# A change to a kernel

A Trainium2 kernel in raw Bass. Each change is traced through the code before it is run; then its result is given, and at the end why.

## The inputs

From the reference program:

~~~python
D_MODEL = 1024
BATCH = 1
SEQ = 1024
DEPTH = 1
CHUNK = 64
D_MIX = D_MODEL
ATTN_WIDTH = D_MIX // 2
HGRN_WIDTH = D_MIX - ATTN_WIDTH
ATTN_HEAD_DIM = 64
ATTN_HEADS = ATTN_WIDTH // ATTN_HEAD_DIM
HGRN_HEAD_DIM = 128
HGRN_HEADS = HGRN_WIDTH // HGRN_HEAD_DIM
LEFT_CHUNKS = 8
BAND = (LEFT_CHUNKS + 1) * CHUNK
REL_CLIP = 128
N_REL = 2 * REL_CLIP + 1
D_FF = 2816
RMS_EPS = 1e-6
PROJ_SIZES = (ATTN_WIDTH, ATTN_WIDTH, ATTN_WIDTH, HGRN_WIDTH, HGRN_WIDTH, HGRN_WIDTH, HGRN_WIDTH)
PROJ_COLS = sum(PROJ_SIZES)
PROJ_SPLITS = tuple(int(v) for v in np.cumsum(PROJ_SIZES)[:-1])
kernel_name = "hybrid_chunk_attn_hgrn2_macaron"
_drawn_inputs = setup_inputs
def setup_inputs(seed: int = 0) -> dict:
    key = jax.random.key(seed)
    ks = jax.random.split(key, 20)
    f32 = jnp.float32
    def w(k, shape, fan_in):
        return jax.random.normal(k, shape, f32) * (fan_in ** -0.5)
    def gain(k, shape):
        return 1.0 + 0.05 * jax.random.normal(k, shape, f32)
    return {
        "x": jax.random.normal(ks[0], (BATCH, SEQ, D_MODEL), f32),
        "ffn1_norm_g": gain(ks[1], (DEPTH, D_MODEL)),
        "ffn1_w_gate": w(ks[2], (DEPTH, D_MODEL, D_FF), D_MODEL),
        "ffn1_w_up": w(ks[3], (DEPTH, D_MODEL, D_FF), D_MODEL),
        "ffn1_w_down": w(ks[4], (DEPTH, D_FF, D_MODEL), D_FF),
        "mix_norm_g": gain(ks[5], (DEPTH, D_MODEL)),
        "w_in": w(ks[6], (DEPTH, D_MODEL, PROJ_COLS), D_MODEL),
        "attn_q_norm_g": gain(ks[7], (DEPTH, ATTN_HEAD_DIM)),
        "attn_k_norm_g": gain(ks[8], (DEPTH, ATTN_HEAD_DIM)),
        "attn_rel_bias": 0.1 * jax.random.normal(ks[9], (DEPTH, ATTN_HEADS, N_REL), f32),
        "hgrn_lower_bounds": 0.1 * jax.random.normal(ks[10], (DEPTH + 1, HGRN_WIDTH), f32),
        "hgrn_out_norm_g": gain(ks[11], (DEPTH, HGRN_HEAD_DIM)),
        "w_out": w(ks[12], (DEPTH, D_MIX, D_MODEL), D_MIX),
        "ffn2_norm_g": gain(ks[13], (DEPTH, D_MODEL)),
        "ffn2_w_gate": w(ks[14], (DEPTH, D_MODEL, D_FF), D_MODEL),
        "ffn2_w_up": w(ks[15], (DEPTH, D_MODEL, D_FF), D_MODEL),
        "ffn2_w_down": w(ks[16], (DEPTH, D_FF, D_MODEL), D_FF),
    }
def setup_inputs(seed=0):
    import zlib
    import numpy as np
    out = dict(_drawn_inputs(seed))
    spreads = {}
    factors = {'attn_q_norm_g': 8.0,
     'attn_k_norm_g': 8.0,
     'attn_rel_bias': 8.0,
     'hgrn_lower_bounds': 8.0,
     'hgrn_out_norm_g': 2.704,
     'ffn2_norm_g': 2.968}
    for name, (base, spread) in spreads.items():
        noise = np.random.default_rng([zlib.crc32(name.encode()), seed]).standard_normal(out[name].shape)
        drawn = base * np.exp(spread * noise) if base else spread * noise
        out[name] = __import__('jax').numpy.asarray(drawn.astype(out[name].dtype))
    for name, factor in factors.items():
        out[name] = (out[name] * factor).astype(out[name].dtype)
    return out
~~~

## The kernel

This version passes the check below. Parts that the changes do not touch are left out, as marked.

~~~python
from contextlib import ExitStack
import numpy as np
import concourse.bass as bass
from concourse import mybir
F32 = mybir.dt.float32
F32R = mybir.dt.float32r
U8 = mybir.dt.uint8
ALU = mybir.AluOpType
ACT = mybir.ActivationFunctionType
AX_X = mybir.AxisListType.X
P = 128
T = 1024
D = 1024
TT = T // P
KT = D // P
HALF = 512
# ... lines 17 to 19 left out
AH = 8
DH = 64
AW = AH * DH
HH = 4
CHUNK = 64
KEY_TILES = 5
BAND = KEY_TILES * P
# ... lines 27 to 30 left out
MASKED = -1.0e30
RING = 4
# ... lines 33 to 44 left out
LEVEL_AT = {2: 0, 3: 1, 5: 2, 6: 3, 8: 4, 9: 5, 10: 6, 12: 7}
TURN_AT, OUTER_AT, READ_AT = 13, 14, 15
LEVELS = 8
FEATURE_ORDER = [(0, 0), (1, 0), (0, 1), (1, 1), (2, 0), (3, 0), (2, 1), (3, 1)]
# ... lines 49 to 59 stand in the diff
    if R == R_FFN2:
        return 4 if t == 7 else 2 * ((t + 1) % 2)
    return 2 * (t % 2)
# ... lines 63 to 69 left out
def build(nc, x, ffn1_norm_g, ffn1_w_gate, ffn1_w_up, ffn1_w_down, mix_norm_g, w_in, attn_q_norm_g,
          attn_k_norm_g, attn_rel_bias, hgrn_lower_bounds, hgrn_out_norm_g, w_out, ffn2_norm_g,
          ffn2_w_gate, ffn2_w_up, ffn2_w_down, identity, masks, out):
    ds = bass.DynSlice
    with ExitStack() as ctx:
        feat = nc.dram_tensor("feat_scratch", [2 * HH * P, T], F32, kind="Internal").ap()
        tok = nc.dram_tensor("tok_scratch", [T, 5, HALF], F32, kind="Internal").ap()
        ro_d = nc.dram_tensor("ro_scratch", [T, HALF], F32, kind="Internal").ap()
        bias_d = nc.dram_tensor("bias_scratch", [AH, P, BAND], F32, kind="Internal").ap()
        ext_d = nc.dram_tensor("ext_scratch", [AH, EXT], F32, kind="Internal").ap()
        def keep(name, shape, dt=F32, where=ctx, side="left"):
            return where.enter_context(nc.sbuf_tensor(name, shape, dt, side=side))
        def sem(name):
            return ctx.enter_context(nc.semaphore(name))
# ... lines 84 to 88 left out
        junk = keep("junk", [P, 1024])
        gain = keep("gain", [P, D])
        ident = keep("ident", [P, P])
# ... lines 92 to 100 left out
        with ExitStack() as c:
            hThi = keep("hThi", [P, KT, T], F32R, c)
            hTlo = keep("hTlo", [P, KT, T], F32R, c)
        with ExitStack() as c:
            vin = keep("v_in", [P, 2, TT, P], where=c)
            qT = keep("qT", [P, 2, T], where=c)
# ... lines 107 to 117 stand in the diff
            sil = keep("sil", [P, 2, HALF], where=c, side="right")
            prod = keep("prod", [P, 2, HALF], where=c, side="right")
        with ExitStack() as c:
            fF = keep("fF", [P, T], where=c, side="right")
            fQ = keep("fQ", [P, T], where=c, side="right")
            hK = keep("hK", [P, T], where=c, side="right")
            hQ = keep("hQ", [P, T], where=c, side="right")
# ... lines 125 to 133 left out
        with ExitStack() as c:
            cat = keep("cat", [P, TT, D], where=c, side="right")
        qin = y[:, 1, :].rearrange("p (t c) -> p t c", t=TT)
        kin = gain[:, :].rearrange("p (t c) -> p t c", t=TT)
        relrow = aT[0:AH, 0:N_REL]
        extrow = kS[0:AH, :, :].rearrange("p a b -> p (a b)")[:, 0:EXT]
        ps = ctx.enter_context(nc.psum_tensor("ps", [P, 8 * HALF], F32))
        def bank(b, n=HALF):
            return ps[:, b * HALF:b * HALF + n]
# ... lines 143 to 168 left out
        proj_done = sem("proj_done")
        proj_evac = sem("proj_evac")
# ... lines 171 to 190 left out
        read_ss = sem("read_ss")
# ... lines 192 to 194 left out
        ro_ready = sem("ro_ready")
        ro_stored = sem("ro_stored")
# ... lines 197 to 199 left out
        bias_stored = sem("bias_stored")
        qk_gain_loaded = sem("qk_gain_loaded")
        qk_gain_ready = sem("qk_gain_ready")
        qk_loaded = [sem(f"{w}_loaded") for w in "qk"]
        av_loaded = [sem(f"av_loaded{p}") for p in range(2)]
        bias_loaded = sem("bias_loaded")
        bias_masked = sem("bias_masked")
        qk_sq = sem("qk_sq")
        qk_ss = sem("qk_ss")
        qk_var = sem("qk_var")
        qk_rstd = sem("qk_rstd")
        qk_normed = sem("qk_normed")
        qk_turned = sem("qk_turned")
        qkT_ready = sem("qkT_ready")
        unit_scores = sem("unit_scores")
        unit_max = sem("unit_max")
        unit_exp = sem("unit_exp")
        unit_turned = sem("unit_turned")
# ... lines 218 to 234 stand in the diff
        def _(sp):
            def piece(n0, adv, src, shape):
                if n0 >= RING:
                    sp.wait_ge(split_lo, n0 - RING + 1 + adv)
                dst = raw[:, n0 % RING, :]
                if shape:
                    dst = dst.rearrange("p (k c) -> p k c", k=shape)
                sp.dma_start(dst, src).then_inc(raw_loaded[n0 % RING], 16)
# ... lines 243 to 277 left out
        def _(pe):
            def three(dst, a, b, first, last):
                (ahi, alo), (bhi, blo) = a, b
                pe.matmul(dst, ahi, bhi, start=first, stop=False)
                pe.matmul(dst, ahi, blo, start=False, stop=False)
                return pe.matmul(dst, alo, bhi, start=False, stop=last)
            def turn_tile(R, t):
# ... lines 285 to 291 stand in the diff
                    q = TT * norm_no(R) + t
                    pe.wait_ge(y_ready, q + 1)
# ... lines 294 to 298 left out
                c0 = turn_bank(R, t) * HALF
                for k in range(KT):
                    mm = pe.transpose(ps[:, c0 + k * P:c0 + (k + 1) * P],
                                      src[:, k * P:(k + 1) * P], ident[:, :])
                mm.then_inc(turned, 1)
# ... lines 304 to 373 left out
            def group(n0, advn, feature, hook):
                base = P_MIX + 4 * n0
                for o in range(8):
                    idx = 8 * n0 + o
                    if idx >= 4:
                        pe.wait_ge(proj_evac, idx - 3 + 8 * advn)
                    else:
                        pe.wait_ge(x_added, A_OUT)
                    if n0 == 0:
                        pe.wait_ge(hT_ready, TT * R_MIX + (4 if o < 2 else 8))
                    for k in range(KT):
                        s = (base + k // 2) % RING
                        if o == 0 and k % 2 == 0:
                            pe.wait_ge(split_lo, base + k // 2 + 1 + 4 * advn)
                        c0 = (k % 2) * HALF
                        if feature:
                            f, h = FEATURE_ORDER[o]
                            a = [w[:, s, c0 + f * P:c0 + (f + 1) * P] for w in (whi, wlo)]
                            b = [v[:, k, h * HALF:(h + 1) * HALF] for v in (hThi, hTlo)]
                        else:
                            a = [v[:, k, o * P:(o + 1) * P] for v in (hThi, hTlo)]
                            b = [w[:, s, c0:c0 + HALF] for w in (whi, wlo)]
                        mm = three(bank(4 + o % 4), a, b, k == 0, k == KT - 1)
                        if o == 7 and k % 2 == 1 and k < KT - 1:
                            mm.then_inc(piece_used, 1)
                        if k == 3:
                            hook(2 * o)
                    mm.then_inc(proj_done, 1)
                    hook(2 * o + 1)
            def hgrn(j):
                def hook(at):
                    if at in LEVEL_AT:
                        L = LEVEL_AT[at]
                        pe.wait_ge(scaled, 9 * j + L + 1)
                        if L == 0:
                            pe.wait_ge(ro_ready, j + 1)
                            for c in range(TT):
                                mm = pe.matmul(ps[:, c * P:(c + 1) * P], hK[:, c * P:(c + 1) * P],
                                               fQ[:, c * P:(c + 1) * P], start=True, stop=True)
                        else:
                            h = 1 << (L - 1)
                            if L >= 3:
                                pe.wait_ge(scores_kept, 8 * j + L - 1)
                            b = 2 + L % 2
                            q = hQ[:, :].rearrange("p (c b two h) -> p c b two h", c=TT, two=2, h=h)
                            for c in range(TT):
                                mm = pe.matmul(
                                    ps[:, b * HALF + c * 64:b * HALF + (c + 1) * 64],
                                    hK[:, c * P:(c + 1) * P], q[:, c, :, 1, :], start=True, stop=True)
                        mm.then_inc(scores_done, 1)
                    elif at == TURN_AT:
                        pe.wait_ge(scaled, 9 * j + 9)
                        for c in range(TT):
                            mm = pe.transpose(ps[:, c * P:(c + 1) * P], hK[:, c * P:(c + 1) * P], ident[:, :])
                        mm.then_inc(k_turned, 1)
                    elif at == OUTER_AT:
                        pe.wait_ge(k_rows, j + 1)
                        pe.wait_ge(v_loaded, 16 * j + 16)
                        pe.wait_ge(scores_kept, 8 * j + 8)
                        for c in range(TT - 1):
                            mm = pe.matmul(ps[:, 2 * HALF + c * P:2 * HALF + (c + 1) * P],
                                           kS[:, c, :], hV[:, c, :], start=True, stop=True)
                        mm.then_inc(outer_done, 1)
                    elif at == READ_AT:
                        pe.wait_ge(state_step, 7 * j + 7)
                        for c in range(TT):
                            dst = ps[:, c * P:(c + 1) * P]
                            mm = pe.matmul(dst, aT[:, c * P:(c + 1) * P], hV[:, c, :],
                                           start=True, stop=(c == 0))
                            if c:
                                mm = pe.matmul(dst, hQ[:, c * P:(c + 1) * P], st[:, c, :],
                                               start=False, stop=True)
                        mm.then_inc(read_done, 1)
                return hook
            def nothing(at):
                return None
            def last_turns(at):
                if at == 1:
                    turn_tile(R_MIX, TT - 2)
                    turn_tile(R_MIX, TT - 1)
            group(0, 0, True, last_turns)
            group(1, 0, True, nothing)
# ... lines 456 to 526 stand in the diff
                for t in range(TT):
                    d = A_OUT + 8 * h + t
# ... lines 529 to 532 left out
                    for k in range(KT):
# ... lines 534 to 536 left out
                        c0 = (k % 2) * HALF
                        mm = three(bank(4 + d % 4), [a[:, k, t * P:(t + 1) * P] for a in (hThi, hTlo)],
                                   [w[:, s, c0:c0 + HALF] for w in (whi, wlo)], k == 0, k == KT - 1)
                        if t == TT - 1 and k % 2 == 1 and k < KT - 1:
                            mm.then_inc(piece_used, 1)
                    mm.then_inc(row_done, 1)
# ... lines 543 to 548 left out
        def _(act):
            def split(n0, adv=0):
                s = n0 % RING
                act.wait_ge(raw_loaded[s], 16 * (n0 // RING + 1) + 4 * adv)
                act.activation(whi[:, s, :], raw[:, s, :], ACT.Copy).then_inc(split_hi, 1)
            def square(R, t):
# ... lines 555 to 557 left out
                elif R == R_MIX:
                    act.wait_ge(x_added, A_FFN1 + ADDS_FFN - 16 + 2 * t + 2)
                else:
                    act.wait_ge(x_added, A_OUT + 8 + t + 1)
# ... lines 562 to 568 stand in the diff
                r = TT * R + t
                act.wait_ge(turned, r + 1)
                c0 = turn_bank(R, t) * HALF
                src = ps[:, c0:c0 + D].rearrange("p (k c) -> p k c", k=KT)
                act.activation(hThi[:, :, t * P:(t + 1) * P], src, ACT.Copy).then_inc(hT_hi_ready, 1)
            def used(group, q, advn=0):
                if q < 3:
                    act.wait_ge(piece_used, 3 * group + q + 1 + 3 * advn)
                elif group < 7:
                    act.wait_ge(proj_done, 8 * group + 8 + 8 * advn)
                else:
                    act.wait_ge(row_done, A_OUT + 8 * (group - 7) + 8)
            def ffn(F, base, adds, tail):
                e_base = 2 * FT * F
                def tile(f0, advf, n0, adv):
                    for h in range(2):
# ... lines 585 to 588 left out
                        act.activation(sil[:, h, :], bank(h), ACT.Silu).then_inc(silu_done, 1)
# ... lines 590 to 635 left out
            def evac(n0, advn, o, func):
                idx = 8 * n0 + o
                act.wait_ge(proj_done, idx + 1 + 8 * advn)
                if idx >= 2:
                    act.wait_ge(proj_stored[o % 2], 16 * (idx // 2) + 64 * advn)
                if func == ACT.Sigmoid:
                    act.activation(stage(o), bank(4 + o % 4), ACT.Sigmoid).then_inc(sig_ready, 1)
                    act.wait_ge(sig_ready, o + 1)
                    f = FEATURE_ORDER[o][0]
                    act.activation(stage(o), stage(o), ACT.Identity, scale=lb[:, 1, f:f + 1],
                                   bias=lb[:, 0, f:f + 1]).then_inc(proj_evac, 1)
                else:
                    act.activation(stage(o), bank(4 + o % 4), func).then_inc(proj_evac, 1)
            def store(n0, advn, o, feature):
                idx = 8 * n0 + o
                act.wait_ge(proj_evac, idx + 1 + 8 * advn)
                if feature:
                    f, h = FEATURE_ORDER[o]
                    row = n0 * HALF + f * P
                    dst = feat[row:row + P, h * HALF:(h + 1) * HALF]
# ... lines 656 to 665 stand in the diff
                       .then_inc(k_rows, 1)
                for q in range(4):
                    used(n0, q, advn)
                    split(P_MIX + 4 * n0 + 4 + q, 4 * advn)
                evac(n0, advn, 7, func)
                store(n0, advn, 7, feature)
# ... lines 672 to 679 stand in the diff
            act.wait_ge(lb_ready, 1)
# ... lines 681 to 725 stand in the diff
                used(7, q)
                split(P_OUT + 4 + q)
# ... lines 728 to 742 left out
        def _(dve):
# ... lines 744 to 843 left out
            dve.tensor_scalar(qkg[:, 0:1], qkg[:, 0:1], DH ** -0.5, None, ALU.mult).then_inc(qk_gain_ready, 1)
            for q in range(4):
                split(P_MIX + 4 + q)
            dve.wait_ge(lb_sig, 1)
            dve.tensor_scalar(lb[:, 1, :], lb[:, 0, :], -1.0, 1.0, ALU.mult, ALU.add).then_inc(lb_ready, 1)
# ... lines 849 to 855 stand in the diff
                    ins.then_inc(hgrn_step, 1)
                    dve.wait_ge(hgrn_step, n[0] + per_head * j)
                def keep_scores(L):
                    if L:
                        dve.wait_ge(mask_set, LEVELS - 1)
                    dve.wait_ge(scores_done, 8 * j + L + 1)
                    if L == 0:
                        dst = aT[:, :].rearrange("p (c t) -> p c t", c=TT)
                        src = ps[:, 0:1024].rearrange("p (c t) -> p c t", c=TT)
                        eye = bass.AP(ident, 0, [list(ident[:, :].ap[0]), [0, TT], [1, P]])
                        dve.tensor_tensor(dst, src, eye, ALU.mult).then_inc(scores_kept, 1)
                        return
                    dve.wait_ge(scores_kept, 8 * j + L)
                    h = 1 << (L - 1)
                    dst = aT[:, :].rearrange("p (b two h) -> p b two h", two=2, h=h)[:, :, 1, :]
                    src = bank(2 + L % 2).rearrange("p (b h) -> p b h", h=h)
                    m = mk[:, (L - 1) * HALF:L * HALF].rearrange("p (b h) -> p b h", h=h)
                    dve.copy_predicated(dst, m, src).then_inc(scores_kept, 1)
                dve.wait_ge(fq_loaded, 32 * j + 32)
                dve.wait_ge(k_turned, j + 1)
                dve.tensor_scalar(hK[:, :], fF[:, :], -1.0, 1.0, ALU.mult, ALU.add).then_inc(scaled, 1)
# ... lines 877 to 879 left out
                dve.nop().then_inc(scaled, 1)
# ... lines 881 to 883 left out
                for L in range(2, LEVELS + 1):
# ... lines 885 to 891 left out
                    dve.wait_ge(scores_done, 8 * j + L)
                    link(dve.tensor_tensor(kk[:, :, 0, :], kk[:, :, 0, :],
                                           tt[:, :, 1:2].to_broadcast([P, nb, s]), ALU.mult))
                    link(dve.tensor_tensor(qq[:, :, 1, :], qq[:, :, 1, :],
                                           tt[:, :, 0:1].to_broadcast([P, nb, s]), ALU.mult))
                    link(dve.tensor_tensor(after, tt[:, :, 0], tt[:, :, 1], ALU.mult))
# ... lines 898 to 903 stand in the diff
                    if c == 0:
                        dve.tensor_copy(st[:, 1, :], kv).then_inc(state_step, 1)
                    else:
                        dve.wait_ge(state_step, 7 * j + c)
                        dve.scalar_tensor_tensor(st[:, c + 1, :], st[:, c, :], before[:, c:c + 1], kv,
                                                 ALU.mult, ALU.add).then_inc(state_step, 1)
# ... lines 910 to 912 left out
                dve.tensor_reduce(sso[:, :], junk[:, :].rearrange("p (c v) -> p c v", c=TT), AX_X,
                                  ALU.add).then_inc(read_ss, 1)
                dve.wait_ge(read_rstd, j + 1)
                dve.wait_ge(gate_gained, j + 1)
                for c in range(TT):
                    last = dve.scalar_tensor_tensor(hG[:, c, :], ps[:, c * P:(c + 1) * P], rso[:, c:c + 1],
                                                    hG[:, c, :], ALU.mult, ALU.mult)
                last.then_inc(ro_ready, 1)
            per_head = 1 + 3 * 7
# ... lines 922 to 985 stand in the diff
                if t == TT - 1:
                    for q in range(4):
                        split(P_OUT + 4 + q)
                add(A_OUT + t, 0, t, 0, 1.0)
# ... lines 990 to 1002 left out
        def _(pool):
            pool.memset(mhalf[:, :], -0.5).then_inc(mhalf_set, 1)
            pool.dma_start(gain[:, :], ffn1_norm_g[0:1, :].to_broadcast([P, D])).then_inc(gain_loaded, 16)
            pool.dma_start(lbs[:, :, :], hgrn_lower_bounds.rearrange("r (h p) -> p r h", p=P),
                           allow_slow_non_contiguous=True).then_inc(lb_loaded, 16)
            pool.dma_start(gn[:, :], hgrn_out_norm_g[0:1, :].to_broadcast([P, P])).then_inc(gn_loaded, 16)
# ... lines 1009 to 1036 left out
            def load_v(j):
                pool.dma_start(hV[:, :, :], tok[:, 0, ds(j * P, P)].rearrange("(t p) c -> p t c", p=P))\
                    .then_inc(v_loaded, 16)
# ... lines 1040 to 1042 left out
            def finish(j):
                pool.wait_ge(gn_loaded, 16)
                pool.wait_ge(g_loaded, 16 * j + 16)
                gb = bass.AP(gn, 0, [list(gn[:, :].ap[0]), [0, TT], [1, P]])
                pool.tensor_tensor(hG[:, :, :], hG[:, :, :], gb, ALU.mult).then_inc(gate_gained, 1)
                pool.wait_ge(read_ss, j + 2)
                pool.nop().then_inc(pool_passed, 1)
                pool.tensor_scalar(rso[:, :], sso[:, :], 1.0 / P, EPS, ALU.mult, ALU.add).then_inc(read_var, 1)
                pool.wait_ge(read_var, j + 1)
                pool.tensor_tensor(rso[:, :], rso[:, :], mhalf[:, 0:TT], ALU.pow).then_inc(read_rstd, 1)
                pool.wait_ge(ro_ready, j + 2)
                pool.dma_start(ro_d[:, ds(j * P, P)].rearrange("(t p) c -> p t c", p=P), hG[:, :, :])\
                    .then_inc(ro_stored, 16)
# ... lines 1056 to 1062 left out
            pool.dma_start(bias_d, skew).then_inc(bias_stored, 16)
# ... lines 1064 to 1069 left out
            with pool.Fori(0, HH - 1) as j:
# ... lines 1071 to 1073 left out
                finish(j)
                pool.wait_ge(read_done, j + 2)
# ... lines 1076 to 1134 stand in the diff
          "attn_q_norm_g", "attn_k_norm_g", "attn_rel_bias", "hgrn_lower_bounds", "hgrn_out_norm_g",
          "w_out", "ffn2_norm_g", "ffn2_w_gate", "ffn2_w_up", "ffn2_w_down"]
# ... lines 1137 to 1149 left out
~~~

## The check

Each version is built for the chip and then run in the instruction-level simulator with its race detector on. The run must end, and the outputs must be finite and agree with the reference within bounds. A version can fail by a data race, a semaphore race, a deadlock, NaN or inf, wrong values, a read of memory that it has not written, or a refusal by the build. The simulator fills memory that was never written with NaN and refuses most reads of bytes that still belong to an earlier tile.

## Change 1, to the kernel above

~~~diff
--- before.py
+++ after.py
@@ -49,11 +49,19 @@
 UNITS = [[(7, 5, 0)], [(6, 5, 0)], [(5, 5, 0)], [(4, 5, 0)],
          [(3, 4, 0), (0, 1, 4 * P)], [(2, 3, 0), (1, 2, 3 * P)]]
 NU = 2 * len(UNITS)
-SQUARE_AT, SUM_AT, NORM_AT, TURN_QK_AT = (2, 3), (4, 5), (6, 7), (8, 10)
+PAIRS = AH // 2
+NV = NU * PAIRS
+SQUARE_AT, SUM_AT, NORM_AT, TURN_QK_AT = (3, 4), (5, 6), (7, 8), (8, 10)
+TURN_OUT_AT = (NU - 1, NU + 2)
 def unit(v):
     return v // NU, v % 2, UNITS[(v % NU) // 2]
 def by_scalar(v):
     return v % 3 == 2
+def extra(v):
+    found = [("qk", v // NU + 1, w) for w in range(2)
+             if v < NV - NU and v % NU == TURN_QK_AT[w]]
+    found += [("out", p, g) for p in range(PAIRS) for g in range(2) if v == NU * p + TURN_OUT_AT[g]]
+    return found[0] if found else None
 def turn_bank(R, t):
     if R == R_FFN1:
         return 2 * (t % 2) + (4 if t >= 4 else 0)
@@ -107,11 +115,12 @@
             kT = keep("kT", [P, 2, T], where=c)
             bias = keep("bias", [P, 2, 2, BAND], where=c)
             S = keep("S", [P, 2, BAND], where=c)
+            outT = keep("outT", [P, 2, T], where=c)
             Pr = keep("Pr", [P, 2, BAND], where=c)
             PT = keep("PT", [P, 2, BAND], where=c)
             nmax = keep("nmax", [P, 2, TT], where=c)
             psumr = keep("psumr", [P, 2, 2, TT], where=c)
-            rcp = keep("rcp", [P, 2, TT], where=c)
+            rcp = keep("rcp", [P, 2, 2, TT], where=c)
         with ExitStack() as c:
             hidhi = keep("hidhi", [P, 2, 2, T], F32R, c, "right")
             hidlo = keep("hidlo", [P, 2, 2, T], F32R, c, "right")
@@ -218,17 +227,21 @@
         PT_by_vector = sem("PT_by_vector")
         PT_by_scalar = sem("PT_by_scalar")
         unit_out = sem("unit_out")
+        outT_ready = sem("outT_ready")
+        out_turned = sem("out_turned")
         rcp_ready = sem("rcp_ready")
         head_out = sem("head_out")
         cat_loaded = sem("cat_loaded")
         dve_passed = sem("dve_passed")
         pool_passed = sem("pool_passed")
         block = ctx.enter_context(nc.Block())
-        def wait_PT(eng, v, i):
+        def wait_PT(eng, v):
             if by_scalar(v):
-                eng.wait_ge(PT_by_scalar, (v + 1) // 3 + 8 * i)
+                eng.wait_ge(PT_by_scalar, (v + 1) // 3)
             else:
-                eng.wait_ge(PT_by_vector, v + 1 - (v + 1) // 3 + 16 * i)
+                eng.wait_ge(PT_by_vector, v + 1 - (v + 1) // 3)
+        def score_bank(v):
+            return 2 * ((v + 1) % 2)
         def norm_no(R):
             return R if R < R_CAT else 2
         @block.sync
@@ -285,7 +298,7 @@
                 r = TT * R + t
                 if R == R_CAT:
                     if t == 0:
-                        pe.wait_ge(head_out, AH)
+                        pe.wait_ge(head_out, 2 * PAIRS)
                         pe.wait_ge(cat_loaded, 16)
                     src = cat[:, t, :]
                 else:
@@ -456,71 +469,96 @@
             group(2, 0, False, nothing)
             pe.nop().then_inc(k_turned, 1)
             pe.nop().then_inc(read_done, 1)
-            with pe.Fori(0, HH) as j:
+            with pe.Fori(0, HH - 1) as j:
                 group(3, j, False, hgrn(j))
-            def turn_qk(pp, w, b, i):
-                pe.wait_ge(qk_normed, 2 * pp + w + 1 + 4 * i)
+            def turn_qk(p, w, b):
+                pe.wait_ge(qk_normed, 2 * p + w + 1)
                 for t in range(TT):
                     mm = pe.transpose(ps[:, b * HALF + t * P:b * HALF + (t + 1) * P],
                                       (qin, kin)[w][:, t, :], ident[:, :])
                 mm.then_inc(qk_turned, 1)
-            def two_pairs(i):
-                def scores(v):
-                    pp, hd, parts = unit(v)
-                    if v >= 2:
-                        pe.wait_ge(unit_max, v - 1 + NU * 2 * i)
-                    if v in (0, NU):
-                        pe.wait_ge(qkT_ready, 2 * pp + 2 + 4 * i)
-                    rows = slice(hd * DH, (hd + 1) * DH)
-                    b = 2 * (v % 2) * HALF
-                    for t, n, c0 in parts:
-                        lo = (t - n + 1) * P
-                        for c, m in ((c0, min(n * P, HALF - c0)), (HALF, c0 + n * P - HALF)):
-                            if c >= c0 and m > 0:
-                                mm = pe.matmul(ps[:, b + c:b + c + m], qT[rows, pp, t * P:(t + 1) * P],
-                                               kT[rows, pp, lo + c - c0:lo + c - c0 + m],
-                                               start=True, stop=True)
-                    mm.then_inc(unit_scores, 1)
-                def turn(v):
-                    pe.wait_ge(unit_exp, v + 1 + NU * 2 * i)
-                    if v >= 1:
-                        wait_PT(pe, v - 1, i)
-                    if v - 1 in TURN_QK_AT:
-                        pe.wait_ge(qkT_ready, TURN_QK_AT.index(v - 1) + 3 + 4 * i)
-                    for c in range(KEY_TILES):
-                        mm = pe.transpose(ps[:, 4 * HALF + c * P:4 * HALF + (c + 1) * P],
-                                          Pr[:, v % 2, c * P:(c + 1) * P], ident[:, :])
-                    mm.then_inc(unit_turned, 1)
-                def values(v):
-                    pp, hd, parts = unit(v)
-                    wait_PT(pe, v, i)
-                    if v in (0, NU):
-                        pe.wait_ge(av_loaded[pp], 16 + 16 * i)
-                    if v in (NU, NU + 1):
-                        pe.wait_ge(head_out, hd + 1 + 4 * i)
-                    for t, n, c0 in parts:
-                        dst = ps[:, (6 + hd) * HALF + t * DH:(6 + hd) * HALF + (t + 1) * DH]
-                        for c in range(n):
-                            mm = pe.matmul(dst, PT[:, v % 2, c0 + c * P:c0 + (c + 1) * P],
-                                           vin[:, pp, t - n + 1 + c, hd * DH:(hd + 1) * DH],
-                                           start=(c == 0), stop=(c == n - 1))
-                    mm.then_inc(unit_out, 1)
-                turn_qk(0, 0, 0, i)
-                turn_qk(0, 1, 2, i)
-                for v in range(2 * NU + 2):
-                    if v < 2 * NU:
-                        scores(v)
-                    if 1 <= v <= 2 * NU:
-                        turn(v - 1)
-                    if v - 1 in TURN_QK_AT:
-                        wait_PT(pe, v - 1, i)
-                        turn_qk(1, TURN_QK_AT.index(v - 1), 4, i)
-                    if v >= 2:
-                        values(v - 2)
-            pe.wait_ge(proj_evac, 56)
-            pe.wait_ge(ro_ready, HH + 1)
-            with pe.Fori(0, 2) as i:
-                two_pairs(i)
+            last_head = hgrn(HH - 1)
+            def last_hook(at):
+                last_head(at)
+                if at == OUTER_AT:
+                    pe.wait_ge(proj_evac, 54)
+                    turn_qk(0, 0, 4)
+                if at == READ_AT:
+                    turn_qk(0, 1, 2)
+            group(3 + HH - 1, 0, False, last_hook)
+            def scores(v):
+                p, hd, parts = unit(v)
+                if v >= 2:
+                    pe.wait_ge(unit_max, v - 1)
+                if v % NU == 0:
+                    pe.wait_ge(qkT_ready, 2 * p + 2)
+                if v == 1:
+                    pe.wait_ge(ro_ready, HH + 1)
+                rows = slice(hd * DH, (hd + 1) * DH)
+                b = score_bank(v) * HALF
+                for t, n, c0 in parts:
+                    lo = (t - n + 1) * P
+                    for c, m in ((c0, min(n * P, HALF - c0)), (HALF, c0 + n * P - HALF)):
+                        if c >= c0 and m > 0:
+                            mm = pe.matmul(ps[:, b + c:b + c + m], qT[rows, p % 2, t * P:(t + 1) * P],
+                                           kT[rows, p % 2, lo + c - c0:lo + c - c0 + m],
+                                           start=True, stop=True)
+                mm.then_inc(unit_scores, 1)
+            def wait_turn_banks(v):
+                what = extra(v - 1)
+                if v == 1:
+                    pe.wait_ge(qkT_ready, 1)
+                elif what is None:
+                    wait_PT(pe, v - 2)
+                elif what[0] == "qk":
+                    pe.wait_ge(qkT_ready, 2 * what[1] + what[2] + 1)
+                else:
+                    pe.wait_ge(head_out, 2 * what[1] + what[2] + 1)
+            def turn(v):
+                pe.wait_ge(unit_exp, v + 1)
+                wait_turn_banks(v + 1)
+                for c in range(KEY_TILES):
+                    mm = pe.transpose(ps[:, 4 * HALF + c * P:4 * HALF + (c + 1) * P],
+                                      Pr[:, v % 2, c * P:(c + 1) * P], ident[:, :])
+                mm.then_inc(unit_turned, 1)
+            def values(v):
+                p, hd, parts = unit(v)
+                wait_PT(pe, v)
+                if v % NU == 0:
+                    pe.wait_ge(av_loaded[p % 2], 16 + 16 * (p // 2))
+                if v >= 2:
+                    pe.wait_ge(outT_ready, v - 1)
+                else:
+                    pe.wait_ge(proj_evac, 56)
+                for q, (t, n, c0) in enumerate(parts):
+                    b = (6 + v % 2) * HALF + q * P
+                    for c in range(n):
+                        mm = pe.matmul(ps[:, b:b + P], vin[:, p % 2, t - n + 1 + c, :],
+                                       PT[:, v % 2, c0 + c * P:c0 + (c + 1) * P],
+                                       start=(c == 0), stop=(c == n - 1))
+                mm.then_inc(unit_out, 1)
+            def turn_out(p, g):
+                pe.wait_ge(outT_ready, NU * p + (NU - 4 if g == 0 else NU))
+                for t in range(4):
+                    c0 = (4 * (1 - g) + t) * P
+                    mm = pe.transpose(ps[:, 4 * HALF + t * P:4 * HALF + (t + 1) * P],
+                                      outT[:, p % 2, c0:c0 + P], ident[:, :])
+                mm.then_inc(out_turned, 1)
+            for v in range(NV + 3):
+                if v < NV:
+                    scores(v)
+                if 1 <= v <= NV:
+                    turn(v - 1)
+                if 2 <= v <= NV + 1:
+                    values(v - 2)
+                what = extra(v)
+                if what is not None:
+                    if v <= NV:
+                        wait_PT(pe, v - 1)
+                    if what[0] == "qk":
+                        turn_qk(what[1], what[2], 4)
+                    else:
+                        turn_out(what[1], what[2])
             turn_tile(R_CAT, 0)
             turn_tile(R_CAT, 1)
             for h in range(2):
@@ -562,7 +600,7 @@
                 if q:
                     act.wait_ge(ss_ready, q)
                 if R == R_FFN2 and t == 0:
-                    act.wait_ge(qk_ss, AH + 1)
+                    act.wait_ge(qk_ss, 2 * PAIRS)
                 act.activation(junk[:, :], xs[:, t, :], ACT.Square,
                                accum_out=ss[:, q:q + 1]).then_inc(ss_ready, 1)
             def hT_hi(R, t):
@@ -656,10 +694,12 @@
                 else:
                     dst = tok[o * P:(o + 1) * P, ds(n0 - 2 + advn, 1), :].rearrange("p a c -> p (a c)")
                 act.dma_start(dst, stage(o)).then_inc(proj_stored[o % 2], 16)
-            def group(n0, advn, func, feature=False, head=None):
+            def group(n0, advn, func, feature=False, head=None, square_at=()):
                 for o in range(7):
                     evac(n0, advn, o, func)
                     store(n0, advn, o, feature)
+                    if o in square_at:
+                        square_qk(0, square_at.index(o))
                 if head is not None:
                     act.wait_ge(k_turned, head + 2)
                     act.activation(kS[:, :, :].rearrange("p a b -> p (a b)"), ps[:, 0:1024], ACT.Copy)\
@@ -672,8 +712,18 @@
                 if head is not None:
                     act.wait_ge(read_done, head + 2)
                     act.wait_ge(read_ss, head + 1)
+                    if square_at:
+                        act.wait_ge(qk_ss, 2)
                     act.wait_ge(ss_ready, 2 * TT)
                     act.activation(junk[:, :], ps[:, 0:1024], ACT.Square).then_inc(read_sq, 1)
+            def square_qk(p, w):
+                act.wait_ge(qk_loaded[w], 16 * p + 16)
+                if p == 0 and w == 0:
+                    act.wait_ge(read_ss, HH)
+                else:
+                    act.wait_ge(qk_ss, 2 * p + w)
+                act.activation(junk[:, :], (qin, kin)[w].rearrange("p a b -> p (a b)"),
+                               ACT.Square).then_inc(qk_sq, 1)
             group(0, 0, ACT.Silu, True)
             act.wait_ge(lb_diff, 1)
             act.activation(lb[:, 0, :], lb[:, 2, :], ACT.Sigmoid).then_inc(lb_sig, 1)
@@ -681,45 +731,52 @@
             group(1, 0, ACT.Sigmoid, True)
             group(2, 0, ACT.Copy)
             group(3, 0, ACT.Silu, head=0)
-            with act.Fori(1, HH) as j:
+            with act.Fori(1, HH - 1) as j:
                 group(3, j, ACT.Copy, head=j)
-            def square_qk(pp, w, i):
-                act.wait_ge(qk_loaded[w], 16 * pp + 16 + 32 * i)
-                act.wait_ge(qk_ss, 2 * pp + w + 1 + 4 * i)
-                act.activation(junk[:, :], (qin, kin)[w].rearrange("p a b -> p (a b)"),
-                               ACT.Square).then_inc(qk_sq, 1)
-            def take_qk(pp, w, b, i):
-                act.wait_ge(qk_turned, 2 * pp + w + 1 + 4 * i)
-                act.activation((qT, kT)[w][:, pp, :], ps[:, b * HALF:b * HALF + T], ACT.Copy,
+            group(3 + HH - 1, 0, ACT.Copy, head=HH - 1, square_at=(2, 4))
+            def take_qk(p, w, b):
+                act.wait_ge(qk_turned, 2 * p + w + 1)
+                act.activation((qT, kT)[w][:, p % 2, :], ps[:, b * HALF:b * HALF + T], ACT.Copy,
                                scale=qkg[:, w:w + 1]).then_inc(qkT_ready, 1)
-            def two_pairs(i):
-                square_qk(0, 0, i)
-                square_qk(0, 1, i)
-                take_qk(0, 0, 0, i)
-                take_qk(0, 1, 2, i)
-                for v in range(2 * NU + 1):
-                    if v < 2 * NU:
-                        pp, hd, parts = unit(v)
-                        act.wait_ge(unit_max, v + 1 + 2 * NU * i)
-                        if v >= 2:
-                            act.wait_ge(unit_turned, v - 1 + 2 * NU * i)
-                        for t, n, c0 in parts:
-                            last = act.activation(Pr[:, v % 2, c0:c0 + n * P], S[:, v % 2, c0:c0 + n * P],
-                                                  ACT.Exp, scale=-1.0, bias=nmax[:, hd, t:t + 1],
-                                                  accum_out=psumr[:, pp, hd, t:t + 1])
-                        last.then_inc(unit_exp, 1)
-                    if v >= 1 and by_scalar(v - 1):
-                        act.wait_ge(unit_turned, v + 2 * NU * i)
-                        if v >= 3:
-                            act.wait_ge(unit_out, v - 2 + 2 * NU * i)
-                        act.activation(PT[:, (v - 1) % 2, :], ps[:, 4 * HALF:4 * HALF + BAND], ACT.Copy)\
-                           .then_inc(PT_by_scalar, 1)
-                    if v in SQUARE_AT:
-                        square_qk(1, SQUARE_AT.index(v), i)
-                    if v - 1 in TURN_QK_AT:
-                        take_qk(1, TURN_QK_AT.index(v - 1), 4, i)
-            with act.Fori(0, 2) as i:
-                two_pairs(i)
+            def keep_out(v):
+                p, hd, parts = unit(v)
+                act.wait_ge(unit_out, v + 1)
+                if p >= 2 and v % NU < 2:
+                    act.wait_ge(out_turned, 2 * (p - 2) + 2)
+                rows = slice(hd * DH, (hd + 1) * DH)
+                for q, (t, n, c0) in enumerate(parts):
+                    b = (6 + v % 2) * HALF + q * P
+                    last = act.activation(outT[rows, p % 2, t * P:(t + 1) * P], ps[rows, b:b + P], ACT.Copy)
+                last.then_inc(outT_ready, 1)
+            act.wait_ge(proj_done, 56)
+            take_qk(0, 0, 4)
+            take_qk(0, 1, 2)
+            for v in range(NV + 2):
+                if v < NV:
+                    p, hd, parts = unit(v)
+                    act.wait_ge(unit_max, v + 1)
+                    if v >= 2:
+                        act.wait_ge(unit_turned, v - 1)
+                    if p >= 2 and v % NU == 0:
+                        act.wait_ge(rcp_ready, 2 * (p - 2) + 2)
+                    for t, n, c0 in parts:
+                        last = act.activation(Pr[:, v % 2, c0:c0 + n * P], S[:, v % 2, c0:c0 + n * P],
+                                              ACT.Exp, scale=-1.0, bias=nmax[:, hd, t:t + 1],
+                                              accum_out=psumr[:, p % 2, hd, t:t + 1])
+                    last.then_inc(unit_exp, 1)
+                if 1 <= v <= NV and by_scalar(v - 1):
+                    act.wait_ge(unit_turned, v)
+                    if v >= 3:
+                        act.wait_ge(unit_out, v - 2)
+                    act.activation(PT[:, (v - 1) % 2, :], ps[:, 4 * HALF:4 * HALF + BAND], ACT.Copy)\
+                       .then_inc(PT_by_scalar, 1)
+                if v >= 2:
+                    keep_out(v - 2)
+                if v < NV - NU and v % NU in SQUARE_AT:
+                    square_qk(v // NU + 1, SQUARE_AT.index(v % NU))
+                what = extra(v)
+                if what is not None and what[0] == "qk":
+                    take_qk(what[1], what[2], 4)
             for t in range(TT):
                 hT_hi(R_CAT, t)
             for q in range(4):
@@ -849,7 +906,7 @@
             for n in (1, 2):
                 for q in range(4):
                     split(P_MIX + 4 * n + 4 + q)
-            def head(j):
+            def head(j, prepare=None):
                 n = [0]
                 def link(ins):
                     n[0] += 1
@@ -898,6 +955,8 @@
                     dve.nop().then_inc(scaled, 1)
                     keep_scores(L - 1)
                     before = after
+                    if prepare and L >= 5:
+                        prepare[L - 5]()
                 dve.wait_ge(outer_done, j + 1)
                 for c in range(TT - 1):
                     kv = ps[:, 2 * HALF + c * P:2 * HALF + (c + 1) * P]
@@ -922,64 +981,60 @@
             dve.wait_ge(ext_stored, 16)
             dve.nop().then_inc(read_ss, 1)
             dve.nop().then_inc(ro_ready, 1)
-            with dve.Fori(0, HH) as j:
+            with dve.Fori(0, HH - 1) as j:
                 head(j)
-            dve.nop().then_inc(qk_ss, 1)
-            def sum_qk(pp, w, i):
-                dve.wait_ge(qk_sq, 2 * pp + w + 1 + 4 * i)
+            def sum_qk(p, w):
+                dve.wait_ge(qk_sq, 2 * p + w + 1)
                 dve.tensor_reduce(ssq[:, w, :], junk[:, :].rearrange("p (g d) -> p g d", d=DH), AX_X,
                                   ALU.add).then_inc(qk_ss, 1)
-            def norm_qk(pp, w, i):
-                dve.wait_ge(qk_rstd, 2 * pp + w + 1 + 4 * i)
+            def norm_qk(p, w):
+                dve.wait_ge(qk_rstd, 2 * p + w + 1)
                 v = (qin, kin)[w].rearrange("p t (h d) -> p (t h) d", d=DH)
                 r = rsq[:, w, :].unsqueeze(2).to_broadcast([P, 16, DH])
                 dve.tensor_tensor(v, v, r, ALU.mult).then_inc(qk_normed, 1)
-            def two_pairs(i):
-                def head_output(pp, hd):
-                    dve.wait_ge(unit_out, NU * pp + NU - 1 + hd + 2 * NU * i)
-                    dve.reciprocal(rcp[:, hd, :], psumr[:, pp, hd, :]).then_inc(rcp_ready, 1)
-                    dve.wait_ge(rcp_ready, 2 * pp + hd + 1 + 4 * i)
-                    dve.tensor_tensor(cat[:, :, ds((4 * i + 2 * pp + hd) * DH, DH)],
-                                      bank(6 + hd).rearrange("p (t d) -> p t d", d=DH),
-                                      rcp[:, hd, :].unsqueeze(2).to_broadcast([P, TT, DH]), ALU.mult)\
-                       .then_inc(head_out, 1)
-                sum_qk(0, 0, i)
-                sum_qk(0, 1, i)
-                norm_qk(0, 0, i)
-                norm_qk(0, 1, i)
-                for v in range(2 * NU + 1):
-                    if v < 2 * NU:
-                        pp, hd, parts = unit(v)
-                        dve.wait_ge(unit_scores, v + 1 + 2 * NU * i)
-                        if v in (0, NU):
-                            dve.wait_ge(bias_masked, 4 * pp + 4 + 8 * i)
-                        if v >= 2:
-                            dve.wait_ge(unit_exp, v - 1 + 2 * NU * i)
-                        dve.nop().then_inc(dve_passed, 1)
-                        for t, n, c0 in parts:
-                            b = 2 * (v % 2) * HALF
-                            last = dve.tensor_tensor_reduce(
-                                S[:, v % 2, c0:c0 + n * P], ps[:, b + c0:b + c0 + n * P],
-                                bias[:, pp, hd, BAND - n * P:BAND], -1.0, 3.0e38, ALU.add, ALU.min,
-                                nmax[:, hd, t:t + 1])
-                        last.then_inc(unit_max, 1)
-                    if v >= 1 and not by_scalar(v - 1):
-                        dve.wait_ge(unit_turned, v + 2 * NU * i)
-                        if v >= 3:
-                            dve.wait_ge(unit_out, v - 2 + 2 * NU * i)
-                        dve.tensor_copy(PT[:, (v - 1) % 2, :], ps[:, 4 * HALF:4 * HALF + BAND])\
-                           .then_inc(PT_by_vector, 1)
-                    if v in SUM_AT:
-                        sum_qk(1, SUM_AT.index(v), i)
-                    if v in NORM_AT:
-                        norm_qk(1, NORM_AT.index(v), i)
-                    if v in (NU, NU + 1):
-                        head_output(0, v - NU)
-                head_output(1, 0)
-                head_output(1, 1)
-            dve.wait_ge(ro_stored, 16 * HH)
-            with dve.Fori(0, 2) as i:
-                two_pairs(i)
+            head(HH - 1, [lambda: sum_qk(0, 0), lambda: norm_qk(0, 0), lambda: sum_qk(0, 1),
+                          lambda: norm_qk(0, 1)])
+            def head_output(p, g):
+                tiles = slice(4 * (1 - g), 4 * (1 - g) + 4)
+                dve.wait_ge(out_turned, 2 * p + g + 1)
+                dve.reciprocal(rcp[:, p % 2, :, tiles], psumr[:, p % 2, :, tiles]).then_inc(rcp_ready, 1)
+                dve.wait_ge(rcp_ready, 2 * p + g + 1)
+                r = rcp[:, p % 2, :, tiles].rearrange("p h t -> p t h").unsqueeze(3).to_broadcast([P, 4, 2, DH])
+                dve.tensor_tensor(cat[:, tiles, p * P:(p + 1) * P].rearrange("p t (h d) -> p t h d", d=DH),
+                                  bank(4).rearrange("p (t h d) -> p t h d", t=4, d=DH), r, ALU.mult)\
+                   .then_inc(head_out, 1)
+            dve.wait_ge(proj_done, 56)
+            for v in range(NV + 3):
+                if v < NV:
+                    p, hd, parts = unit(v)
+                    dve.wait_ge(unit_scores, v + 1)
+                    if v % NU == 0:
+                        dve.wait_ge(bias_masked, 4 * p + 4)
+                    if v >= 2:
+                        dve.wait_ge(unit_exp, v - 1)
+                    for t, n, c0 in parts:
+                        b = score_bank(v) * HALF
+                        last = dve.tensor_tensor_reduce(
+                            S[:, v % 2, c0:c0 + n * P], ps[:, b + c0:b + c0 + n * P],
+                            bias[:, p % 2, hd, BAND - n * P:BAND], -1.0, 3.0e38, ALU.add, ALU.min,
+                            nmax[:, hd, t:t + 1])
+                    last.then_inc(unit_max, 1)
+                if 1 <= v <= NV and not by_scalar(v - 1):
+                    dve.wait_ge(unit_turned, v)
+                    if v >= 3:
+                        dve.wait_ge(unit_out, v - 2)
+                    dve.tensor_copy(PT[:, (v - 1) % 2, :], ps[:, 4 * HALF:4 * HALF + BAND])\
+                       .then_inc(PT_by_vector, 1)
+                if v < NV - NU:
+                    if v % NU in SUM_AT:
+                        sum_qk(v // NU + 1, SUM_AT.index(v % NU))
+                    if v % NU in NORM_AT:
+                        norm_qk(v // NU + 1, NORM_AT.index(v % NU))
+                what = extra(v)
+                if what is not None and what[0] == "out":
+                    if what[1] == 0 and what[2] == 0:
+                        dve.wait_ge(ro_stored, 16 * HH)
+                    head_output(what[1], what[2])
             hT_lo(R_CAT, 0)
             hT_lo(R_CAT, 1)
             for t in range(TT):
@@ -1076,59 +1131,56 @@
                 load_v(j + 1)
                 pool.wait_ge(ro_stored, 16 * j + 16)
                 load_g(j + 1)
-            finish(HH - 1)
             def load_qk(p):
                 for w in range(2):
-                    pool.dma_start((qin, kin)[w], tok[:, 2 + w, ds(p * P, P)].rearrange("(t p) c -> p t c", p=P))\
-                        .then_inc(qk_loaded[w], 16)
-            def load_v_bias(i, pp):
-                p = 2 * i + pp
-                pool.dma_start(vin[:, pp, :, :], tok[:, 4, ds(p * P, P)].rearrange("(t p) c -> p t c", p=P))\
-                    .then_inc(av_loaded[pp], 16)
-                pool.dma_start(bias[:, pp, :, :], bias_d[ds(2 * p, 2), :, :].rearrange("h t s -> t h s"))\
+                    pool.dma_start((qin, kin)[w], tok[:, 2 + w, p * P:(p + 1) * P]
+                                   .rearrange("(t p) c -> p t c", p=P)).then_inc(qk_loaded[w], 16)
+            def load_bias(p):
+                pool.dma_start(bias[:, p % 2, :, :], bias_d[2 * p:2 * p + 2].rearrange("h t s -> t h s"))\
                     .then_inc(bias_loaded, 16)
-                pool.wait_ge(bias_loaded, 32 * i + 16 * pp + 16)
+            def load_v(p):
+                pool.dma_start(vin[:, p % 2, :, :], tok[:, 4, p * P:(p + 1) * P]
+                               .rearrange("(t p) c -> p t c", p=P)).then_inc(av_loaded[p % 2], 16)
+            def mask_bias(p):
+                pool.wait_ge(bias_loaded, 16 * p + 16)
                 for hd in range(2):
-                    pool.memset(bias[CHUNK:P, pp, hd, 0:CHUNK], MASKED).then_inc(bias_masked, 1)
-                    pool.memset(bias[0:CHUNK, pp, hd, BAND - CHUNK:BAND], MASKED).then_inc(bias_masked, 1)
-            def qk_rms(i, pp):
+                    pool.memset(bias[CHUNK:P, p % 2, hd, 0:CHUNK], MASKED).then_inc(bias_masked, 1)
+                    pool.memset(bias[0:CHUNK, p % 2, hd, BAND - CHUNK:BAND], MASKED).then_inc(bias_masked, 1)
+                pool.wait_ge(bias_masked, 4 * p + 4)
+            def qk_rms(p):
                 for w in range(2):
-                    n = 4 * i + 2 * pp + w
-                    pool.wait_ge(qk_ss, n + 2)
+                    n = 2 * p + w
+                    pool.wait_ge(qk_ss, n + 1)
                     pool.tensor_scalar(rsq[:, w, :], ssq[:, w, :], 1.0 / DH, EPS, ALU.mult, ALU.add)\
                         .then_inc(qk_var, 1)
                     pool.wait_ge(qk_var, n + 1)
                     pool.tensor_tensor(rsq[:, w, :], rsq[:, w, :], mhalf[:, 0:16], ALU.pow).then_inc(qk_rstd, 1)
-            pool.wait_ge(bias_stored, 16)
             stored(6)
             pool.wait_ge(y_ready, 2 * TT)
             pool.wait_ge(turned, 2 * TT)
             load_qk(0)
+            qk_rms(0)
+            finish(HH - 1)
+            pool.wait_ge(bias_stored, 16)
             pool.wait_ge(proj_done, 56)
+            load_bias(0)
+            mask_bias(0)
             stored(7)
-            load_v_bias(0, 0)
-            pool.wait_ge(bias_masked, 4)
-            qk_rms(0, 0)
-            pool.wait_ge(qk_turned, 2)
-            load_qk(1)
-            load_v_bias(0, 1)
-            pool.wait_ge(ro_stored, 16 * HH)
-            pool.dma_start(cat[:, :, HALF:D], ro_d.rearrange("(t p) c -> p t c", p=P)).then_inc(cat_loaded, 16)
-            pool.wait_ge(bias_masked, 8)
-            qk_rms(0, 1)
-            pool.wait_ge(qk_turned, 4)
-            load_qk(2)
-            pool.wait_ge(unit_out, NU)
-            load_v_bias(1, 0)
-            pool.wait_ge(bias_masked, 12)
-            qk_rms(1, 0)
-            pool.wait_ge(qk_turned, 6)
-            load_qk(3)
-            pool.wait_ge(unit_out, 2 * NU)
-            load_v_bias(1, 1)
-            pool.wait_ge(bias_masked, 16)
-            qk_rms(1, 1)
-            pool.wait_ge(qk_turned, 8)
+            load_v(0)
+            for p in range(1, PAIRS):
+                pool.wait_ge(qk_turned, 2 * p)
+                load_qk(p)
+                if p >= 2:
+                    pool.wait_ge(unit_out, NU * (p - 1))
+                load_bias(p)
+                load_v(p)
+                mask_bias(p)
+                if p == 1:
+                    pool.wait_ge(ro_stored, 16 * HH)
+                    pool.dma_start(cat[:, :, HALF:D], ro_d.rearrange("(t p) c -> p t c", p=P))\
+                        .then_inc(cat_loaded, 16)
+                qk_rms(p)
+            pool.wait_ge(qk_turned, 2 * PAIRS)
             pool.dma_start(gain[:, :], ffn2_norm_g[0:1, :].to_broadcast([P, D])).then_inc(gain_loaded, 16)
             rms(R_FFN2)
 _NAMES = ["x", "ffn1_norm_g", "ffn1_w_gate", "ffn1_w_up", "ffn1_w_down", "mix_norm_g", "w_in",
~~~

### Trace

1. Hunks in order.
- Constants: `PAIRS`=4, `NV`=48, shifted square, sum and norm slots, `TURN_OUT_AT`=(11,14), `extra`.
- SBUF: `outT` [P,2,T] added; `rcp` gains a pair axis.
- Semaphores `outT_ready`, `out_turned`; `wait_PT` loses its loop term; `score_bank`.
- PE: loop over three heads, the fourth unrolled with `turn_qk(0,…)` in hooks; attention unrolled over 48 units; `values` now yields [dims, queries] in bank 6 or 7; `turn_out` into bank 4.
- ACT: squares of pair 0 inside group 6, `keep_out`, unrolled loop; `qk_ss` threshold 8.
- DVE: `prepare` steps in head 3, `head_output` by half pair, `dve_passed` nop gone.
- Pool: `load_qk(0)`, `qk_rms(0)` before `finish(HH - 1)`; a loop over pairs.

2. Space. The attention scope shares the left region with `hThi`+`hTlo` (65536 B per partition). `vin`, `qT`, `kT`, `outT` take 4·8192 = 32768, `bias` 10240, `S`, `Pr`, `PT` 3·5120 = 15360, small ones 64+128+128: 58688 B. This is below the 65536 already held.

3. Do the unrolled counts of group 6 match the old j=3? `group(3 + HH - 1, 0, …)`: idx = 48+o, against 24+o with 8·3. `proj_stored` gives 16·(24+o//2), against 16·(12+o//2)+192. `piece_used` 3·6+q+1, `proj_done` 56. `ds(n0 - 2 + advn, 1)` is slot 4. All agree. Whether the unseen part of `head` takes a Python j is not shown, but the printed uses are arithmetic.

4. Can head 3 lock up with the preparation? ACT squares w=0 after o=2, needing `qk_loaded[0]` (Pool, after `stored(6)`) and `read_ss` 4 = nop + heads 0–2. DVE at L=5 issues the `scaled` nop and `keep_scores(4)`, needing PE hook 8, then sums: `qk_ss` 1. PE's projection at o=4 needs only evac of o=0, so hook 8 is reachable. ACT squares w=1 after o=4 with `qk_ss` 1. L=6 norms w=0 (Pool `qk_rstd` 1), L=7 sums w=1, L=8 norms w=1. PE hooks 10, 12 and 13 need `scaled` from L=6, 7 and 8, each issued before that level's prepare; hook 13 waits for L=7's sum, whose square needs only `proj_done` of o=4, already given. Pool does not need `finish(3)` for any of it, and DVE reaches `gate_gained` only afterwards. No cycle.

5. Buffers in that window. `junk`: the second square waits `qk_ss` 1; the read square waits `if square_at: act.wait_ge(qk_ss, 2)`. `square_qk(1,0)` follows ACT's wait on `unit_max`, which DVE gives after head 3's reduction of `junk`. `qin`/`kin` alias `y[:,1]` and `gain`; an unseen user of these inside head 3 cannot be judged. The old order did load them with stores of group 6 possibly pending.

6. PSUM during the hooks. `turn_qk(0, 0, 4)` takes banks 4, 5 after `pe.wait_ge(proj_evac, 54)`, i.e. o=5 evacuated (idx 53); the open accumulation o=7 is in bank 7, so `start` there is not cleared. `turn_qk(0, 1, 2)` takes banks 2, 3 after `state_step` 7j+7, so the outer products were read. Then `turn(0)` waits `qkT_ready` 1, `scores(0)` (bank 2) waits 2, `scores(1)` (bank 0) waits `ro_ready` 5, which is one nop plus four heads. Values 0 and 1 in banks 6, 7 wait `proj_evac` 56.

7. Reuse of the hT bytes: ACT and DVE wait `proj_done` 56 before `qT`, `S`, `Pr`; Pool does before `bias` and `vin`. The PE queue completes matmuls in order (the Trainium skill's TensorE page), so 56 covers every reader. These waits hold on each writer.

8. Middle trips, banks 4–5. Loop v: scores(v), turn(v−1), values(v−2), extra(v). At v=8, `wait_PT(pe, v - 1)` covers PT 7, `turn_qk` follows, and turn(8) in loop 9 waits `qkT_ready` 3. At 11, `turn_out(0,0)` after PT 10; turn(11) in loop 12 waits `head_out` 1. At 14 the second half; turn(14) waits `head_out` 2. Ordinary trips wait PT v−2. Last: 47 out, turn(47) waits `head_out` 7, values(47) at 49 waits PT 47, 50 out. `range(NV + 3)` reaches 50.

9. Does `outT` hold what is transposed? Units 0–7 of a pair are tiles 7, 6, 5, 4 for both heads; g=0 waits 12p+8 and reads tiles 4–7. g=1 waits 12p+12 and reads 0–3. `keep_out(12p+11)` runs in ACT loop 12p+13, before PE's 12p+14 needs it. Product: vin[keys,128 dims] transposed times PT[keys, queries], rows of one head kept, same start partitions in and out. Each part's group in the bank ends before the next `start`. Transposed back, bank 4 is [tokens, t, h, d], and `r` is [P,4,2,DH] from `rcp` as t h: layouts agree.

10. Slots. `values(v)` waits `outT_ready` v−1, so bank 6+v%2 was drained of v−2. `outT[p%2]` waits `out_turned` 2(p−2)+2; `psumr` waits `rcp_ready` likewise. `S` waits `unit_exp` v−1, `Pr` `unit_turned` v−1, `PT` `unit_out` v−2. `nmax` is rewritten twelve units on. `qT[p%2]` is rewritten after `qk_turned`, behind all scores of pair p−2 on PE. `bias` and `vin` wait `unit_out` 12(p−1), which covers pair p−2.

11. Cycles in the steady loop: DVE 14 waits `out_turned` 2, needing ACT 13 and PT 13 (13%3=1, DVE, earlier in loop 14). DVE norm at 7 needs Pool's `qk_rms(p)`; Pool for p=2 needs `unit_out` 12 (PE loop 13), ahead of v=17; for p=1 it needs `ro_stored` 64 from its own finish. Nothing waits forward.

12. Tail and names. `cat` is written by DVE after `ro_stored` 64, and the CAT turns wait `head_out` 8 and `cat_loaded`; `turn_out` waited `outT_ready` 48, so banks 6, 7 are free. The second `load_v` is defined after the hgrn calls are traced. `qk_ss` totals 8 without the nop, and `qk_rms` uses n+1. No printed line waits on `dve_passed`; its nop only followed waits that remain before the reduction.

13. Weighing: no fault appears in the printed lines. The riskiest new access is the transposes of pair 0 into banks 4–5 during projection 7, closed by `pe.wait_ge(proj_evac, 54)`; next is early use of `junk`, closed by `read_ss` HH and `qk_ss` 2. Remaining doubt is an unseen alias in head 3 and the removed nop. The forecast is a pass.

Verdict before the run: it passes the check (chance of passing: 80 in 100).

### Result

The version passed the check.

## Why change 1 passed

A near version failed with a data race:

~~~text
RaceCondition: Serialization hazard (Pool instruction with Q7 core 0 writing SBUF partitions 64-79 then Pool instruction with Q7 core 4 writing SBUF partitions 64-79): the earlier instruction is Pool instruction #101 and engine Pool is only synchronized with Pool instructions through #93 when the current instruction issues; two Q7 cores both reading, or both writing, the same 16 SBUF partitions at the same time can corrupt data and hang the Pool engine (seen on trn2 hardware). Make the Pool engine wait for the earlier instruction's completion before it issues the current one.
Earlier instruction:
[cut]
~~~

From that version to this one:

~~~diff
--- before.py
+++ after.py
@@ -1147,4 +1147,5 @@
                     pool.memset(bias[CHUNK:P, p % 2, hd, 0:CHUNK], MASKED).then_inc(bias_masked, 1)
                     pool.memset(bias[0:CHUNK, p % 2, hd, BAND - CHUNK:BAND], MASKED).then_inc(bias_masked, 1)
+                pool.wait_ge(bias_masked, 4 * p + 4)
             def qk_rms(p):
                 for w in range(2):
~~~

The easiest place to break is the Pool stream for pairs 1 to 3, where `qk_rms(p)` directly follows `mask_bias(p)` apart from a wait on `ro_stored` and a DMA at p=1. `pool.memset(bias[CHUNK:P, p % 2, hd, 0:CHUNK], MASKED)` starts at partition 64, so Q7 core 0 writes partitions 64-79. The `rsq` `tensor_scalar` starts at partition 0, so core 4 writes 64-79.

The message states the rule: where two Q7 cores write the same 16 partitions, Pool must be synchronized with the earlier instruction before it issues the later one. The GPSIMD page agrees that consecutive Pool instructions are no barrier.

The near version lacks only `pool.wait_ge(bias_masked, 4 * p + 4)`. Its pair is likely an upper memset of pair 1 (#101) and the first `rsq` write. The remaining waits, `ro_stored` 64 and `qk_ss` 3, do not stand in: the stores behind the first were issued before these memsets, and DVE gives the second at v=5, having waited only for `bias_masked` 4. It waits for 8 at v=12.

Here the wait needs 8 at p=1, all four memsets of that pair included. The opposite order is closed too: for p from 1 on, `mask_bias(p)` follows `qk_turned` 2p, reached through `qk_normed` and `qk_rstd`. The kernel before the change had `pool.wait_ge(bias_masked, 8)` before `qk_rms(0, 1)`.

On a chip. No chip run of this version is shown, and a pass in the simulator leaves that open.

The trace in hindsight. The forecast was right, but no step examined the Pool hazard that broke the near version; step 10 treats `bias` only as slot reuse, and step 13 ranks banks 4–5 as the riskiest access. Steps 6 and 8–11 do close the bank, slot and cycle risks.

Step 4 is false in "whose square needs only `proj_done` of o=4": `square_qk(0, 1)` also waits `qk_loaded[1]` 16 and `qk_ss` 1.

Step 3 rested on an unseen part of `head`, step 5 on a possible unseen alias of `qin` or `kin`. The pass settles both doubts, and the one over the removed nop, for the simulator.

To carry over. When Pool instructions are reordered or loops over them unrolled, compare the start partitions of neighbouring Pool writes. Where two starts give the same 16 partitions to different Q7 cores, find the wait or an explicit drain that covers the earlier one's completion.
